# A change to a kernel

A Trainium2 kernel in raw Bass. Each change is traced through the code before it is run; then its result is given, and at the end why.

## The inputs

From the reference program:

~~~python
D_MODEL = 1024
BATCH = 1
SEQ = 256
DEPTH = 2
CHUNK = 64
Q_BLOCK = 128
EPS = 1e-6
HEAD_DIM = 64
FOX_HEADS = 8
FOX_W = FOX_HEADS * HEAD_DIM
SB_HEADS = 8
SB_W = SB_HEADS * HEAD_DIM
MLA_HEADS = 8
MLA_Q_RANK = 384
MLA_KV_RANK = 256
MLA_NOPE = 64
MLA_ROPE = 32
MLA_V = 64
MLA_W = MLA_HEADS * MLA_V
ROPE_BASE = 10000.0
N_BRANCH = 3
D_FF = -(-8 * D_MODEL // (3 * 256)) * 256
SPLIT_WIDTHS = (3 * FOX_W, FOX_HEADS, MLA_Q_RANK, MLA_KV_RANK, MLA_ROPE, 3 * SB_W, N_BRANCH * D_MODEL)
IN_WIDTH = int(sum(SPLIT_WIDTHS))
SPLIT_POINTS = [int(p) for p in np.cumsum(SPLIT_WIDTHS)[:-1]]
GRID_W = 64
CTX_LEN = 256
NEG_INF = -1e30
NA_HEADS = 8
NA_HEAD_DIM = 64
NA_WIDTH = NA_HEADS * NA_HEAD_DIM
NA_KH = 8
NA_KW = 16
SGU_GROUPS = 8
SGU_WIDTH = D_MODEL - NA_WIDTH
SGU_GROUP_DIM = SGU_WIDTH // SGU_GROUPS
SGU_CHUNK = 128
HYB_IN = 3 * NA_WIDTH + 2 * SGU_WIDTH
RET_HEADS = 8
RET_QK_DIM = D_MODEL // RET_HEADS
RET_V_DIM = 2 * RET_QK_DIM
RET_CHUNK = 128
D_FF_2 = 2816
def setup_inputs(seed=0):
    out = dict(first_inputs(seed))
    for name, value in second_inputs(seed + 1).items():
        if name != "x":
            out[name + "_2"] = value
    return out
def setup_inputs(seed=0):
    import zlib
    import numpy as np
    out = dict(_drawn_inputs(seed))
    spreads = {}
    factors = {'b_ada': 3.357,
     'g_mla_q': 8.0,
     'g_mla_kv': 4.997,
     'na_rpb_2': 27.712,
     'ffn_conv_b_2': 5.203,
     'sgu_b_2': 2.843}
    for name, (base, spread) in spreads.items():
        noise = np.random.default_rng([zlib.crc32(name.encode()), seed]).standard_normal(out[name].shape)
        drawn = base * np.exp(spread * noise) if base else spread * noise
        out[name] = __import__('jax').numpy.asarray(drawn.astype(out[name].dtype))
    for name, factor in factors.items():
        out[name] = (out[name] * factor).astype(out[name].dtype)
    return out
~~~

## The kernel

This version passes the check below. Parts that the changes do not touch are left out, as marked.

~~~python
from contextlib import ExitStack
import numpy as np
import concourse.bass as bass
from concourse import mybir
F32 = mybir.dt.float32
F32R = mybir.dt.float32r
BF16 = mybir.dt.bfloat16
I32 = mybir.dt.int32
ACT = mybir.ActivationFunctionType
ALU = mybir.AluOpType
AX = mybir.AxisListType
P = 128
T = 256
D = 1024
KD = D // P
DEPTH = 2
H = 8
DH = 64
W = H * DH
WT = W // P
N_BRANCH = 3
MLA_Q, MLA_KV, ROPE = 384, 256, 32
KQ, KKV = MLA_Q // P, MLA_KV // P
DFF = 2816
FT = DFF // P
EPS = 1e-6
NEG = -1e30
N_ADA = 6 * KD
N_COND = 3
ADA_EARLY = 2 * KD
ADA_FIRST_PARTS = 8
# ... lines 32 to 34 left out
TILES_PER_PANEL = 8
PANEL = TILES_PER_PANEL * TILE
RING = 7
BANKS = 8
SIGMAS = 11
LAG = 2
# ... lines 41 to 50 left out
T2 = 2 * T
CONV = 3
GRID, WIN = 64, 16
# ... lines 54 to 61 left out
MISC = {}
for _name, _n in (("g_final", KD), ("gn_g", RVT), ("log_decay", 2 * H)):
    MISC[_name] = (sum(n for _, n in MISC.values()), _n)
N_MISC = sum(n for _, n in MISC.values())
# ... lines 66 to 79 left out
    chunk = np.where(j // 64 <= p // 64, 0.0, NEG)
# ... lines 81 to 85 left out
    first = np.clip(p % GRID - WIN // 2, 0, GRID - WIN)
# ... lines 87 to 108 left out
    at, out = 0, {}
# ... lines 110 to 128 left out
    at = np.cumsum([0, fox, H, mq, mkv, ROPE, 3 * W, 3 * D])
# ... lines 130 to 164 left out
    w, w_out = stationary(i["ffn_w_in_2"][j]), i["ffn_w_out_2"][j]
    for c, (first, last) in enumerate(parts_of(j)):
# ... lines 167 to 187 left out
        self.sem, self.per_layer = sem, per_layer
# ... lines 189 to 213 left out
def order_block2():
    def ffn(j):
        o = [f"norm{2 + 2 * j}"]
        for c in range(len(parts_of(j))):
# ... lines 218 to 224 stand in the diff
            o += [f"na_score{2 * i + q}" for q in range(2)] if i < H else [f"na_score{H + i}"]
        n = i - 2
# ... lines 227 to 243 left out
def two_blocks(nc, tape, ada_first_in, adas, consts, par1, cond_in, pos_in, x_in, par2_in, misc_in, ctx_in, bias_in,
# ... lines 245 to 248 left out
    ORDER = order_block1()
    GROUP = {name: g for g, name in enumerate(ORDER)}
    ORDER2 = order_block2()
    GROUP2 = {name: g for g, name in enumerate(ORDER2)}
    with ExitStack() as ctx:
        def sb(name, *shape, dt=F32):
            return ctx.enter_context(nc.sbuf_tensor(name, [P, *shape], dt))
        def semaphore(name):
            return ctx.enter_context(nc.semaphore(name))
        def signal(name, per_layer):
            return Signal(semaphore(name), per_layer)
        with nc.sbuf_tensor("ring", [P, RING, PANEL], F32) as ring:
# ... lines 261 to 264 left out
        cst = sb("cst", n_const)
        par1_all = sb("par1_all", DEPTH, N_PAR1)
        par = sb("par", N_PAR1)
        ada_sums = sb("ada_sums", N_ADA, 2)
        mod = sb("mod", N_ADA, 2)
# ... lines 270 to 273 left out
        par2 = sb("par2", DEPTH, N_PAR2)
        misc = sb("misc", N_MISC)
        gains = sb("gains", 4, 2, KD)
        ada_junk = sb("ada_junk", D, dt=BF16)
        ps = ctx.enter_context(nc.psum_tensor("ps", [P, BANKS, 512], F32))
        WORK = 26232
        with nc.sbuf_tensor("work", [P, WORK + (ADA_SLOTS + N_COND) * D], F32) as work:
# ... lines 281 to 295 left out
        def at(a, *shape):
            return shaped(work[:, a:a + int(np.prod(shape))], shape)
        def at_r(a, *shape):
# ... lines 299 to 301 left out
            with ExitStack() as held:
                if a:
                    held.enter_context(nc.sbuf_tensor(f"before_part{parts[0]}", [P, a], F32))
# ... lines 305 to 312 left out
        def const(name):
            a, n = cat[name]
            return cst[:, a:a + n]
# ... lines 316 to 318 left out
        def par2_of(j, name, a=0, n=None):
            first, width = PAR2[name]
            return par2[:, j, first + a:first + a + (width if n is None else n)]
        def misc_of(name):
            first, width = MISC[name]
            return misc[:, first:first + width]
# ... lines 325 to 327 left out
        xt = x[:, :, 0:T]
        sq = x[:, :, T:T2]
        U = place(2, KD, T)
# ... lines 331 to 352 left out
        rstds = [carve(T), keys[:, 0, 0:T], keys[:, 1, 0:T]]
# ... lines 354 to 363 left out
        rstd2 = carve(T2)
# ... lines 365 to 370 left out
        na_qk = carve(2 * WT, T2)
# ... lines 372 to 375 left out
        SGU = place(2 * WT, T2)
# ... lines 377 to 381 left out
        WIDE_SQ, WIDE_Y = BASE2, BASE2 + 12 * D
# ... lines 383 to 395 left out
        DECAY = place(2, 4, T)
# ... lines 397 to 414 left out
        late_sq = at(DECAY + 8 * T, KD, T)
# ... lines 416 to 421 left out
        loaded = {n: semaphore(f"loaded_{n}") for n in ("cst", "par1", "cond", *(f"ada{q}" for q in range(ADA_FIRST_PARTS)),
                                                        "pos", "x", "par2", "misc", "ctx", "na",
                                                        "axial", "dist", "mask")}
# ... lines 425 to 428 left out
        ADA_LATE = N_ADA - ADA_EARLY
        ada_made = signal("ada_made", ADA_LATE + 2 * ADA_EARLY)
        group_done = signal("group_done", len(ORDER))
        mod_made = signal("mod_made", 5)
        squared = signal("squared", 2 * KD)
        log_mean = signal("log_mean", 4)
# ... lines 435 to 437 left out
        u_made = signal("u_made", 2 * KD)
# ... lines 439 to 474 left out
        ffn_whole = signal("ffn_whole", FT)
        hidden_round = signal("hidden_round", FT)
        hidden_made = signal("hidden_made", FT)
        x_ready = signal("x_ready", KD)
# ... lines 479 to 495 left out
        for f in range(KD):
# ... lines 497 to 499 left out
            FREED[f"w_out{f}"], FREED[f"down{f}"] = (x_mixed, f), (x_ready, KD + f)
        for f in range(FT):
# ... lines 502 to 513 stand in the diff
        assert ADA2_BEFORE == 2 * ADA_SLOTS
        def ada2_beside(f):
# ... lines 516 to 523 stand in the diff
        mod2_made = signal("mod2_made", 2 * 10)
        y2_copied = signal("y2_copied", POSTS * KD)
        y2_added = signal("y2_added", 2 * KD)
        y2_squared = signal("y2_squared", POSTS * KD)
# ... lines 528 to 579 left out
        ret_root = signal("ret_root", H)
        ret_normed = signal("ret_normed", H)
# ... lines 582 to 588 stand in the diff
        for f in range(KD):
            FREED2[f"out1_0_{f}"] = (y2_copied, KD + f)
            for c in range(1, 3):
                FREED2[f"out1_{c}_{f}"] = (y2_added, (c - 1) * KD + f)
# ... lines 593 to 610 left out
        for f in range(RVT):
            FREED2[f"ret_g{f}"] = (ret_g_made, f)
        for h in range(H):
            FREED2[f"ret_score{h}_0"], FREED2[f"ret_score{h}_1"] = (ret_decayed, 2 * h), (ret_decayed, 2 * h + 1)
            FREED2[f"ret_o{h}"], FREED2[f"ret_mean{h}"] = (ret_copied, h), (ret_centred, h)
# ... lines 616 to 622 stand in the diff
            return 2 * n + q if n < H else H + n
# ... lines 624 to 630 stand in the diff
            b = (WT, WT + 2, 0, 2)[c]
            return sgu_in[:, b:b + 2, :].rearrange("p a b -> p (a b)")
# ... lines 633 to 640 left out
        READ, READ2 = {}, {}
# ... lines 642 to 644 left out
        def _(sp):
            for s in range(RING):
                if s == 2:
                    sp.wait_ge(loaded[f"ada{ADA_FIRST_PARTS - 1}"], 16)
# ... lines 649 to 668 left out
        def _(pe):
            tile_at = [0]
            base = [0]
            def take(n):
                panel, first = divmod(tile_at[0], TILES_PER_PANEL)
# ... lines 674 to 680 left out
            def linear(dst, moving, ready=None):
                for k, (mr, ml) in enumerate(moving):
# ... lines 683 to 685 left out
                    mm = pe.matmul(dst, lhsT=wl, rhs=mr, start=(k == 0), stop=False)
# ... lines 687 to 689 left out
                    mm = pe.matmul(dst, lhsT=wr, rhs=ml, start=False, stop=(k == len(moving) - 1))
                return mm
            def stream(dsts, blocks, ready=None):
                n = len(blocks[0])
                last = []
                for k in range(n):
# ... lines 696 to 698 left out
                    for b, dst in enumerate(dsts):
                        xr, xl = blocks[b][k]
                        mm = pe.matmul(dst, lhsT=xr, rhs=wl, start=(k == 0), stop=False)
                        if ends and b == len(dsts) - 1:
                            mm.then_inc(panel_used, 1)
                        pe.matmul(dst, lhsT=xr, rhs=wr, start=False, stop=False)
                        mm = pe.matmul(dst, lhsT=xl, rhs=wr, start=False, stop=(k == n - 1))
# ... lines 706 to 710 left out
            for l in range(DEPTH):
                base[0], tile_at[0] = l * PANELS_1, 0
                uk = pairs(u_r, u_l, KD)
                def open_bank(name):
                    START[name] = tile_at[0] // TILES_PER_PANEL
                    g = GROUP[name]
# ... lines 717 to 726 stand in the diff
                        pe.wait_ge(*sig(n, l))
                        mm = pe.matmul(dst, lhsT=const("ones"), rhs=part, start=(k == 0), stop=(k == len(parts) - 1))
                    mm.then_inc(group_done.sem, 1)
                def rows(h):
                    return slice(64 * (h % 2), 64 * (h % 2) + 64)
                def project(name, moving, ready=None):
                    linear(open_bank(name)[:, 0:T], moving, ready).then_inc(group_done.sem, 1)
                    READ[name] = tile_at[0] // TILES_PER_PANEL
                def values(branch, src_r, src_l, n_k):
                    names = [f"{branch}_v{b}" for b in range(2)]
                    blocks = [pairs(src_r, src_l, n_k, slice(b * P, (b + 1) * P)) for b in range(2)]
# ... lines 738 to 745 stand in the diff
                values("fox", u_r, u_l, KD)
# ... lines 747 to 765 left out
                def score(s):
# ... lines 767 to 769 left out
                    if b == 0:
                        pe.wait_ge(*qk_made(WT + t, l))
                        pe.wait_ge(*cum_made(0, l))
                        for q0, c0, n in ((0, 0, P), (P, P, T)):
                            pe.matmul(dst[:, c0:c0 + n], lhsT=fox_qk[r, t, q0:q0 + P], rhs=fox_qk[r, WT + t, 0:n],
                                      start=True, stop=False)
                            mm = pe.matmul(dst[:, c0:c0 + n], lhsT=const("ident")[0:H, h:h + 1].to_broadcast([H, P]),
                                           rhs=neg_cum[0:H, 0:n], start=False, stop=True)
                    elif b == 1:
# ... lines 779 to 781 left out
                        for q0, c0, n in ((0, 0, P), (P, P, T)):
                            pe.matmul(dst[:, c0:c0 + n], lhsT=mla_q[r, t, q0:q0 + P], rhs=mla_k[r, t, 0:n],
                                      start=True, stop=False)
                            mm = pe.matmul(dst[:, c0:c0 + n], lhsT=q_rope[rr, rt, q0:q0 + P], rhs=k_rope[rr, 0:n],
                                           start=False, stop=True)
                    else:
                        pe.wait_ge(*qk_made(3 * WT + t, l))
                        pe.matmul(dst[:, 0:T], lhsT=sb_qk[r, WT + t, 0:P], rhs=sb_qk[r, t, 0:T], start=True, stop=True)
                        mm = pe.matmul(dst[:, T:3 * P], lhsT=sb_qk[r, WT + t, P:T], rhs=sb_qk[r, t, P:T],
                                       start=True, stop=True)
                    mm.then_inc(group_done.sem, 1)
                def by_keys(s):
                    b, h = divmod(s, H)
                    dst = open_bank(f"keys{s}")
                    if b < 2:
                        pe.wait_ge(*probs_made(2 * s + 1, l))
                        for c in range(3):
                            mm = pe.transpose(dst[:, c * P:(c + 1) * P], probs[:, s % 3, c * P:(c + 1) * P],
                                              const("ident"))
                    else:
# ... lines 802 to 805 left out
                        mm = pe.matmul(dst[:, T:3 * P], lhsT=const("after"), rhs=keep[:, T:3 * P],
                                       start=True, stop=True)
                    mm.then_inc(group_done.sem, 1)
                def weighted_values(s):
# ... lines 810 to 820 left out
                    pe.matmul(dst[:, P:T], lhsT=v[:, 1, cols], rhs=keys[:, s % 2, T:3 * P], start=False, stop=True)\
                        .then_inc(group_done.sem, 1)
                for i in range(STEPS + 3):
# ... lines 824 to 833 left out
                    if 2 <= i < STEPS + 2:
# ... lines 835 to 846 stand in the diff
                START2[name] = tile_at[0] // TILES_PER_PANEL
                g = GROUP2[name]
                if g >= BANKS:
                    freed, n = FREED2[ORDER2[g - BANKS]]
                    pe.wait_ge(*freed(n))
                return bank2(name)
            def project2(name, moving, ready=None):
                n = moving[0][0].shape[-1]
                linear(open2(name)[:, 0:n], moving, ready).then_inc(group2_done.sem, 1)
                READ2[name] = tile_at[0] // TILES_PER_PANEL
            def stat2(name, sig, m, src, n):
                dst = open2(name)[:, 0:n]
                for k in range(KD):
                    pe.wait_ge(*sig(m * KD + k))
                    mm = pe.matmul(dst, lhsT=const("ones"), rhs=src[:, k, 0:n], start=(k == 0), stop=(k == KD - 1))
                mm.then_inc(group2_done.sem, 1)
            def values2(names, ready=None):
                blocks = [pairs(u2_r, u2_l, KD, slice(b * P, (b + 1) * P)) for b in range(4)]
                for mm in stream([open2(n) for n in names], blocks, ready):
                    mm.then_inc(group2_done.sem, 1)
                READ2[names[-1]] = tile_at[0] // TILES_PER_PANEL
            def feed_forward2(j):
# ... lines 869 to 874 left out
                for c, (first, last) in enumerate(parts_of(j)):
# ... lines 876 to 879 left out
                    for f in range(KD):
# ... lines 881 to 888 stand in the diff
                project2(f"na_qk{f}", uk)
# ... lines 890 to 892 left out
            pe.wait_ge(loaded["na"], 16 * 3)
            for t in range(WT):
                dst = open2(f"mix{t}")
                for b in range(4):
                    for g in range(2):
                        c0 = (2 * t + g) * DH
                        mm = pe.matmul(dst[64 * g:64 * g + 64, b * P:(b + 1) * P], lhsT=sgu_in[:, WT + b, c0:c0 + DH],
                                       rhs=sgu_w[:, 2 * t + g, :], start=True, stop=True)
                mm.then_inc(group2_done.sem, 1)
            values2([f"na_v{b}" for b in range(4)])
            def na_scores(n):
# ... lines 904 to 914 left out
                for q in range(2):
                    mm = pe.matmul(dst[:, q * T:(q + 1) * T], lhsT=q_t[:, T + q * P:T + (q + 1) * P], rhs=k_t[:, T:T2],
                                   start=True, stop=True)
                mm.then_inc(group2_done.sem, 1)
            def na_by_keys(n):
                for q in range(2):
# ... lines 921 to 923 left out
                    for k in range(4 if n < H else 2):
                        c = k * P if n < H else k * T + q * P
                        mm = pe.transpose(dst[:, c:c + P], na_probs[:, n % 3, q, k * P:(k + 1) * P], const("ident"))
# ... lines 927 to 1005 left out
        def _(act):
# ... lines 1007 to 1037 left out
            for l in range(DEPTH):
                base[0] = l * PANELS_1
                def finished(name):
                    act.wait_ge(*done(name, l))
                    if name in READ:
                        round_panels(READ[name] + RING)
# ... lines 1044 to 1048 left out
                def queries_keys(branch, dst, beside=None):
                    for f in range(2 * WT):
                        if beside is not None:
                            beside(f)
                        act.wait_ge(*done(f"{branch}_qk{f}", l))
# ... lines 1054 to 1060 stand in the diff
                    act.wait_ge(*log_mean(which, l))
                    act.activation(dst, dst, ACT.Exp, scale=-0.5).then_inc(rstd_made.sem, 1)
                def load_ada(t):
                    if t >= ADA_SLOTS:
# ... lines 1065 to 1074 stand in the diff
                    .then_inc(fox_soft.sem, 1)
                act.wait_ge(*fox_soft(0, l))
                act.activation(fox_l[0:H, :], fox_l[0:H, :], ACT.Exp, scale=-1.0).then_inc(fox_soft.sem, 1)
                act.wait_ge(*fox_soft(1, l))
                act.activation(fox_l[0:H, :], fox_l[0:H, :], ACT.Ln, bias=1.0).then_inc(fox_soft.sem, 1)
# ... lines 1080 to 1082 left out
                for f in range(KQ + KKV):
                    act.wait_ge(*done(f"lat{f}", l))
                    act.activation(latent[:, f, :], bank(f"lat{f}")[:, 0:T], ACT.Copy).then_inc(lat_made.sem, 1)
                    act.activation(sq[:, f, :], bank(f"lat{f}")[:, 0:T], ACT.Square).then_inc(lat_sq.sem, 1)
# ... lines 1087 to 1094 stand in the diff
                        act.activation(lat_r[:, f, :], latent[:, f, :], ACT.Copy).then_inc(lat_round.sem, 1)
                queries_keys("sb", sb_qk, lambda f: round_latent(f - 1) if f else None)
                finished("sb_v1")
                for n, dst in enumerate((mla_q, mla_k)):
                    for f in range(WT):
                        name = f"mla_{'qk'[n]}{f}"
                        act.wait_ge(*done(name, l))
                        act.activation(dst[:, f, :], bank(name)[:, 0:T], ACT.Copy).then_inc(nope_made.sem, 1)
# ... lines 1103 to 1110 left out
                def first_half(s):
                    b, h = divmod(s, H)
                    if b < 2:
                        for q, cols in enumerate(halves):
                            act.wait_ge(*max_made(2 * s + q, l))
                            act.activation(probs[:, s % 3, cols], probs[:, s % 3, cols], ACT.Exp,
                                           bias=neg_max[:, s, q:q + 1], accum_out=sums[:, s, q:q + 1])\
# ... lines 1118 to 1137 left out
                for i in range(STEPS + 3):
# ... lines 1139 to 1156 left out
                    if 2 <= i < STEPS + 2:
# ... lines 1158 to 1160 left out
                            act.wait_ge(*done(f"branch{b - 1}_{KD - 1}", l))
                        act.wait_ge(*done(f"pv{i - 2}", l))
# ... lines 1163 to 1172 stand in the diff
                    act.activation(hidden_r[:, f, :], ffn_h[:, f % 3, :], ACT.Copy).then_inc(hidden_round.sem, 1)
# ... lines 1174 to 1179 stand in the diff
                    sigmoid(ffn_e[:, f % 3, :], bank(f"ffn_gate{f}")[:, 0:T], ffn_soft, f, l)
                    finished(f"ffn_gate{f}")
                    if f >= 1:
# ... lines 1183 to 1190 stand in the diff
            def finished2(name):
                act.wait_ge(*done2(name))
                if name in READ2:
                    round_panels(min(READ2[name] + RING, sum(PANELS_2)))
            def inverse_rms2(name, dst):
                act.wait_ge(*done2(name))
                act.activation(dst, bank2(name)[:, 0:dst.shape[-1]], ACT.Ln, scale=1.0 / D, bias=const("eps"))\
                    .then_inc(log_mean2.sem, 1)
                act.wait_ge(*log_mean2(ROOT[name]))
                act.activation(dst, dst, ACT.Exp, scale=-0.5).then_inc(rstd2_made.sem, 1)
            def load_ada2(t):
                if t >= ADA_SLOTS:
                    act.wait_ge(*ada2_made(ada2_last(t - ADA_SLOTS)))
                act.dma_start(ada_slot(t), adas[DEPTH * N_ADA + t]).then_inc(ada_landed[t % ADA_SLOTS], 16)
            def load_ada2_pair(n):
# ... lines 1206 to 1220 stand in the diff
                    a.then_inc(u2_round.sem, 1)
            def outputs(m, c, n_parts, beside=None):
                for f in range(KD):
                    name = f"out{m}_{c}_{f}"
                    n = T2 if m < 2 else T
                    act.wait_ge(*done2(name))
# ... lines 1227 to 1229 left out
                    if c == n_parts - 1:
# ... lines 1231 to 1233 left out
                        act.activation(YSQ_OF[m][:, f, :], src, ACT.Square).then_inc(y2_squared.sem, 1)
# ... lines 1235 to 1239 left out
            def feed_forward2(j, beside):
# ... lines 1241 to 1243 left out
                def mids(f):
                    for half in range(2):
# ... lines 1246 to 1250 left out
                        act.activation(conv[:, half, f % 2, :], bank2(name)[:, 0:n], ACT.Identity,
                                       bias=par2_of(j, "conv_b", at, 1), scale=par2_of(j, "conv_w", 2 * FT + at, 1))\
# ... lines 1253 to 1260 left out
                def round_hidden(f):
                    g = j * FT + f
                    act.wait_ge(*conv_whole(g))
                    if f >= slots:
                        part = [c for c, (a, b) in enumerate(parts_of(j)) if a <= f - slots < b][0]
                        act.wait_ge(*done2(f"out{1 + 2 * j}_{part}_{KD - 1}"))
                    act.activation(h_r[:, f % slots, :], raw[:, f % 2, :], ACT.Copy).then_inc(hidden2_round.sem, 1)
                for c, (first, last) in enumerate(parts_of(j)):
# ... lines 1269 to 1274 left out
                    if last == FT:
# ... lines 1276 to 1290 stand in the diff
                    act.activation(na_qk[:, f, :], bank2(f"na_qk{f}"), ACT.Copy, scale=DH ** -0.5 if f < WT else 1.0)\
                        .then_inc(na_qk_made.sem, 1)
                    finished2(f"na_qk{f}")
                    if f < ADA2_PAIRS[0]:
                        load_ada2_pair(f)
            def gelu(c):
# ... lines 1297 to 1299 left out
                act.activation(t, part, ACT.Square).then_inc(gelu_sq.sem, 1)
                act.wait_ge(*gelu_in(c))
                act.activation(t, t, ACT.Exp, scale=-2.0 * (2.0 / np.pi) ** 0.5).then_inc(gelu_soft.sem, 1)
                act.wait_ge(*gelu_soft(3 * c))
                act.activation(t, t, ACT.Ln, bias=1.0).then_inc(gelu_soft.sem, 1)
                act.wait_ge(*gelu_soft(3 * c + 1))
                act.activation(t, t, ACT.Exp, scale=-1.0).then_inc(gelu_soft.sem, 1)
# ... lines 1307 to 1321 left out
                    act.activation(ln_rstd, ln_var, ACT.Ln, scale=1.0 / W, bias=const("eps")).then_inc(ln_root.sem, 1)
# ... lines 1323 to 1456 left out
        def _(dve):
# ... lines 1458 to 1499 left out
            dve.memset(ada_sums[:, :, 0:1], 0.0).then_inc(prep.sem, 1)
            dve.wait_ge(*prep(9))
            dve.wait_ge(loaded["x"], 16)
            dve.memset(ada_sums[:, :, 1:2], 0.0).then_inc(x_ready.sem, KD)
# ... lines 1504 to 1509 left out
            dve.tensor_scalar(rope_c[:, :], rope_c[:, :], -2.0, 1.0, ALU.mult, ALU.add).then_inc(prep.sem, 1)
            dve.tensor_scalar(rope_s[:, :], rope_s[:, :], const("rope_sign"), None, ALU.mult).then_inc(prep.sem, 1)
            for t in range(ADA_EARLY):
                ada_product(ada_first[:, t, :], ada_sums[:, t, 0:1], cond[:, 0, :], ada_early,
                            ada_early(t - 1) if t else None, (loaded[f"ada{t * ADA_FIRST_PARTS // ADA_EARLY}"], 16))
# ... lines 1515 to 1520 stand in the diff
                    return t.rearrange("p (a b) -> p a b", b=P)[:, 0:3:2, :]
                def ada(t):
                    landed_t = (ada_landed[t % ADA_SLOTS], l * (N_ADA // ADA_SLOTS * 16) + 16 * (t // ADA_SLOTS + 1))
                    late = t < ADA_LATE
# ... lines 1525 to 1531 left out
                    dve.tensor_tensor(mod[:, first:last, 0], ada_sums[:, first:last, 0], par_of("b_ada")[:, first:last], ALU.add)\
                        .then_inc(mod_made.sem, 1)
                    dve.wait_ge(*mod_made(n, l))
                def gain(dst, g, chunk, n):
                    dve.scalar_tensor_tensor(dst[:, :], mod[:, chunk * KD:(chunk + 1) * KD, 0], 1.0, par_of(g),
                                             ALU.add, ALU.mult).then_inc(mod_made.sem, 1)
# ... lines 1538 to 1700 left out
                for f in range(FT):
# ... lines 1702 to 1708 left out
                    dve.wait_ge(*done(f"ffn_up{f}", l))
                    dve.tensor_tensor(ffn_h[:, slot, :], ffn_gu[:, slot, :], bank(f"ffn_up{f}")[:, 0:T], ALU.mult)\
                        .then_inc(ffn_whole.sem, 1)
                    if f >= 1:
                        hidden_rest(f - 1)
# ... lines 1714 to 1719 stand in the diff
                    dve.scalar_tensor_tensor(xt[:, f, :], bank(f"down{f}")[:, 0:T], mod[:, 5 * KD + f, 0:1], xt[:, f, :],
                                             ALU.mult, ALU.add).then_inc(x_ready.sem, 1)
            def ada2(t):
                landed_t = (ada_landed[t % ADA_SLOTS], DEPTH * (N_ADA // ADA_SLOTS * 16) + 16 * (t // ADA_SLOTS + 1))
                n_cond = ada2_conds(t)
                for c in range(n_cond):
                    n = ada2_last(t) - (n_cond - 1 - c)
                    to = (ADA_EARLY + t) % N_ADA
                    ada_product(ada_slot(t), ada_sums[:, to, c:c + 1], cond[:, 1 + c, :], ada2_made,
                                ada2_made(n - 1) if n else ada_made(ADA_LATE + 2 * ADA_EARLY - 1, DEPTH - 1), landed_t)
# ... lines 1730 to 1759 stand in the diff
                        a.then_inc(scaled2.sem, 1)
                    k = n - LAG
                    if k < 0:
                        continue
                    dve.wait_ge(*u2_round((m - 1) * KD + k))
                    for cols, c in halves_of(m):
                        a = dve.scalar_tensor_tensor(u2_l[:, k, cols], SQ_OF[m][:, k, cols], mod[:, chunk * KD + k, c:c + 1],
                                                     u2_r[:, k, cols].bitcast(F32), ALU.add, ALU.subtract)
# ... lines 1768 to 1774 stand in the diff
                            a = dve.scalar_tensor_tensor(Y_OF[m][:, i, cols], Y_OF[m][:, i, cols], gains[:, kind, c, i:i + 1],
                                                         rstd2[:, cols], ALU.mult, ALU.mult)
# ... lines 1777 to 1781 left out
                    dve.tensor_tensor(x[:, k, 0:n], x[:, k, 0:n], Y_OF[m][:, k, :], ALU.add).then_inc(x2_made.sem, 1)
            def feed_forward2(j, beside):
# ... lines 1784 to 1817 left out
                for c, (first, last) in enumerate(parts_of(j)):
# ... lines 1819 to 1828 left out
                    if c > 0:
                        for f in range(KD):
                            name, y = f"out{1 + 2 * j}_{c}_{f}", Y_OF[1 + 2 * j][:, f, :]
                            ahead2(name)
# ... lines 1833 to 1844 stand in the diff
                b = na_bias[:, q].rearrange("p h (k c) -> p (h k) c", c=GRID)
                dve.tensor_tensor(b, b, const("na_mask").unsqueeze(1).to_broadcast([P, H * ROWS, GRID]), ALU.add)\
                    .then_inc(bias_masked.sem, 1)
            def gelu(c):
                part, t = gelu_part(c), sgu_t[:, c % 2, :]
                dve.wait_ge(*gelu_sq(c))
                dve.tensor_scalar(t, t, 0.044715, 1.0, ALU.mult, ALU.add).then_inc(gelu_poly.sem, 1)
# ... lines 1852 to 2046 left out
    par2 = np.zeros((P, DEPTH, N_PAR2), np.float32)
# ... lines 2048 to 2052 left out
    misc = np.concatenate([feature_major(i["g_final"]), feature_major(i["ret_gn_g_2"][0]),
                           np.broadcast_to(i["ret_log_decay_2"][0].reshape(1, -1), (P, 2 * H))], 1)
# ... lines 2055 to 2083 left out
~~~

## The check

Each version is built for the chip and then run in the instruction-level simulator with its race detector on. The run must end, and the outputs must be finite and agree with the reference within bounds. A version can fail by a data race, a semaphore race, a deadlock, NaN or inf, wrong values, a read of memory that it has not written, or a refusal by the build. The simulator fills memory that was never written with NaN and refuses most reads of bytes that still belong to an earlier tile.

## Change 1, to the kernel above

~~~diff
--- before.py
+++ after.py
@@ -218,7 +218,7 @@
             o += [f"conv{j}_{f}_{n}" for f in made_before(j, c) for n in range(2)]
             o += [f"out{1 + 2 * j}_{c}_{f}" for f in range(KD)]
         return o + [f"post{1 + 2 * j}"]
-    o = ["norm0", "norm1"] + [f"sgu_g{b}" for b in range(4)] + [f"na_qk{f}" for f in range(2 * WT)]
+    o = ["norm1", "norm0"] + [f"sgu_g{b}" for b in range(4)] + [f"na_qk{f}" for f in range(2 * WT)]
     o += [f"sgu_u{f}" for f in range(WT)] + [f"mix{t}" for t in range(WT)] + [f"na_v{b}" for b in range(4)]
     for i in range(2 * H + 3):
         if i < 2 * H:
@@ -502,12 +502,14 @@
             FREED[f"ffn_gate{f}"], FREED[f"ffn_up{f}"] = (ffn_prod, f), (ffn_whole, f)
         LAST_IN_BANK = {GROUP[name] % BANKS: FREED[name] for name in ORDER[-BANKS:]}
         assert all(freed is x_ready for freed, _ in LAST_IN_BANK.values())
+        STAT_BANK, CTX_BANK = GROUP["down0"] % BANKS, GROUP[f"ffn_up{FT - 1}"] % BANKS
         def bank(name):
-            return ps[:, GROUP[name] % BANKS]
+            return ps[:, STAT_BANK if name == "stat_mix" else GROUP[name] % BANKS]
         def done(name, l):
             return group_done(GROUP[name], l)
         NORMS, POSTS = 5, 4
-        ROOT = {name: n for n, name in enumerate(("norm0", "norm1", "post0", "norm2", "post1", "norm3", "post2", "norm4", "post3"))}
+        ROOT = {name: n for n, name in enumerate(("norm1", "norm0", "norm1x", "post0", "norm2", "post1", "norm3", "post2", "norm4", "post3"))}
+        ROOT_MADE = {name: n for n, name in enumerate(("norm1", "norm0", "norm0_root", *(list(ROOT)[2:])))}
         group2_done = signal("group2_done", len(ORDER2))
         ADA2_PAIRS = (6, 9)
         ADA2_BEFORE = N_ADA - 2 * FT
@@ -516,8 +518,10 @@
             return range(ADA_LATE + ADA2_BEFORE + 2 * f, ADA_LATE + ADA2_BEFORE + 2 * f + 2)
         ada2_made = signal("ada2_made", 2 * ADA_LATE + 2 * ADA_EARLY + ADA_LATE)
         squared2 = signal("squared2", NORMS * KD)
-        log_mean2 = signal("log_mean2", NORMS + POSTS)
-        rstd2_made = signal("rstd2_made", NORMS + POSTS)
+        log_mean2 = signal("log_mean2", NORMS + POSTS + 1)
+        rstd2_made = signal("rstd2_made", NORMS + POSTS + 2)
+        lat_power = signal("lat_power", 1)
+        final_x = signal("final_x", KD)
         scaled2 = signal("scaled2", NORMS * KD)
         u2_round = signal("u2_round", (NORMS - 1) * KD)
         u2_made = signal("u2_made", (NORMS - 1) * KD)
@@ -582,7 +586,8 @@
         ret_gated = signal("ret_gated", H)
         ret_round = signal("ret_round", H)
         ret_parted = signal("ret_parted", RVT)
-        FREED2 = {name: (log_mean2, n) for name, n in ROOT.items()}
+        FREED2 = {name: (log_mean2, n) for name, n in ROOT.items() if name != "norm1x"}
+        FREED2["norm0"] = (lat_power, 0)
         for m in range(POSTS):
             for f in range(KD):
                 FREED2[f"out{m}_0_{f}"] = (y2_squared, m * KD + f)
@@ -616,7 +621,7 @@
             FREED2[f"ret_var{h}"] = (ret_log, h)
         assert set(FREED2) == set(ORDER2)
         def bank2(name):
-            return ps[:, GROUP2[name] % BANKS]
+            return ps[:, {"norm0": STAT_BANK, "norm1": CTX_BANK}.get(name, GROUP2[name] % BANKS)]
         def done2(name):
             return group2_done(GROUP2[name])
         def na_part(n, q):
@@ -624,7 +629,9 @@
         def halves_of(m):
             return ((slice(0, T), 0), (slice(T, T2), 1)) if m < 4 else ((slice(0, T), 0),)
         wide_sq, wide_y = at(WIDE_SQ, KD, T2), at(WIDE_Y, KD, T2)
-        SQ_OF = [at(WIDE_SQ, KD, T), at(SGU, KD, T2), wide_sq, wide_sq, late_sq]
+        SQ_OF = [at(SGU, KD, 2, T), at(SGU, KD, T2), wide_sq, wide_sq, late_sq]
+        ctx_sq = at(U + 4 * T, KD, T)
+        lat_log, lat_rstd, lat_inv = rstds
         Y_OF = [wide_y, wide_y, thin_y, thin_y]
         YSQ_OF = [wide_sq, at(U2, KD, T2), ret_q, at(U2, KD, T)]
         def gelu_part(c):
@@ -717,10 +724,36 @@
                     if g >= BANKS:
                         freed, n = FREED[ORDER[g - BANKS]]
                         pe.wait_ge(*freed(n, l))
+                    elif g == STAT_BANK:
+                        pe.wait_ge(*log_mean(0, l))
                     else:
                         freed, n = LAST_IN_BANK[g]
                         pe.wait_ge(*freed(n - KD, l))
                     return bank(name)
+                def stat_part(k):
+                    dst = bank("stat_mix")[:, 0:T]
+                    pe.wait_ge(*squared(k, l + 1))
+                    mm = pe.matmul(dst, lhsT=const("ones"), rhs=sq[:, k, :], start=(k == 0), stop=(k == KD - 1))
+                    if k == KD - 1:
+                        mm.then_inc(group_done.sem, 1)
+                def stat_last(k):
+                    pe.wait_ge(*squared2(KD + k))
+                    mm = pe.matmul(bank2("norm0"), lhsT=const("ones"), rhs=SQ_OF[0][:, k, :, :].rearrange("p a t -> p (a t)"),
+                                   start=(k == 0), stop=(k == KD - 1))
+                    if k == KD - 1:
+                        mm.then_inc(group2_done.sem, 1)
+                def stat_ctx(k):
+                    pe.wait_ge(*ffn_whole(FT - 1, l))
+                    pe.wait_ge(*squared2(k))
+                    mm = pe.matmul(bank2("norm1")[:, 0:T], lhsT=const("ones"), rhs=ctx_sq[:, k, :], start=(k == 0), stop=(k == KD - 1))
+                    if k == KD - 1:
+                        mm.then_inc(group2_done.sem, 1)
+                def stat_mixed(k):
+                    dst = (open_bank("stat_ffn") if k == 0 else bank("stat_ffn"))[:, 0:T]
+                    pe.wait_ge(*squared(KD + k, l))
+                    mm = pe.matmul(dst, lhsT=const("ones"), rhs=sq[:, k, :], start=(k == 0), stop=(k == KD - 1))
+                    if k == KD - 1:
+                        mm.then_inc(group_done.sem, 1)
                 def stat(name, parts):
                     dst = open_bank(name)[:, 0:T]
                     for k, (sig, n, part) in enumerate(parts):
@@ -738,8 +771,13 @@
                     for mm in stream([open_bank(n) for n in names], blocks):
                         mm.then_inc(group_done.sem, 1)
                     READ[names[-1]] = tile_at[0] // TILES_PER_PANEL
-                pe.wait_ge(loaded["cst"], 16)
-                stat("stat_mix", [(squared, k, sq[:, k, :]) for k in range(KD)])
+                if l == 0:
+                    pe.wait_ge(loaded["cst"], 16)
+                    for k in range(KD):
+                        pe.wait_ge(*squared(k))
+                        mm = pe.matmul(bank("stat_mix")[:, 0:T], lhsT=const("ones"), rhs=sq[:, k, :],
+                                       start=(k == 0), stop=(k == KD - 1))
+                    mm.then_inc(group_done.sem, 1)
                 project("fox_f", uk, lambda k: u_made(k, l))
                 for f in range(2 * WT):
                     project(f"fox_qk{f}", uk)
@@ -835,12 +873,22 @@
                         weighted_values(i - 2)
                 for f in range(KD):
                     project(f"w_out{f}", pairs(mix_r, mix_l, KD), (lambda k: mix_made(k, l)) if f == 0 else None)
-                stat("stat_ffn", [(squared, KD + k, sq[:, k, :]) for k in range(KD)])
+                    if f >= LAG:
+                        stat_mixed(f - LAG)
+                for f in range(KD - LAG, KD):
+                    stat_mixed(f)
                 for f in range(FT):
                     project(f"ffn_gate{f}", uk, (lambda k: u_made(KD + k, l)) if f == 0 else None)
                     project(f"ffn_up{f}", uk)
                 for f in range(KD):
                     project(f"down{f}", pairs(hidden_r, hidden_l, FT), (lambda k: hidden_made(k, l)) if f == 0 else None)
+                    if l == DEPTH - 1 and f == 1:
+                        for k in range(KD):
+                            stat_ctx(k)
+                    if f >= LAG:
+                        (stat_part if l < DEPTH - 1 else stat_last)(f - LAG)
+                for f in range(KD - LAG, KD):
+                    (stat_part if l < DEPTH - 1 else stat_last)(f)
                 assert tile_at[0] == TILES_1
             base[0], tile_at[0] = DEPTH * PANELS_1, 0
             def open2(name):
@@ -881,8 +929,6 @@
                         project2(f"out{1 + 2 * j}_{c}_{f}", [(h_r[:, k % slots, :], h_l[:, k % slots, :]) for k in range(first, last)],
                                  (lambda k: hidden2_made(j * FT + first + k)) if f == 0 else None)
                 stat2(f"post{1 + 2 * j}", y2_squared, 1 + 2 * j, YSQ_OF[1 + 2 * j], n)
-            stat2("norm0", squared2, 0, SQ_OF[0], T)
-            stat2("norm1", squared2, 1, SQ_OF[1], T2)
             uk = pairs(u2_r, u2_l, KD)
             values2([f"sgu_g{b}" for b in range(4)], lambda k: u2_made(k))
             for f in range(2 * WT):
@@ -1054,7 +1100,7 @@
                         act.activation(dst[:, f, :], bank(f"{branch}_qk{f}")[:, 0:T], ACT.Copy,
                                        scale=DH ** -0.5 if f < WT else 1.0).then_inc(qk_made.sem, 1)
                         finished(f"{branch}_qk{f}")
-                def inverse_rms(which, name, n):
+                def inverse_rms(which, name, n, l):
                     dst = rstds[which % 3]
                     act.wait_ge(*done(name, l))
                     act.activation(dst, bank(name)[:, 0:T], ACT.Ln, scale=1.0 / n, bias=const("eps")).then_inc(log_mean.sem, 1)
@@ -1065,10 +1111,11 @@
                         act.wait_ge(*ada_made(ada_last(t - ADA_SLOTS), l))
                     act.dma_start(ada_slot(t), adas[l * N_ADA + t])\
                         .then_inc(ada_landed[t % ADA_SLOTS], 16)
-                for k in range(KD):
-                    act.wait_ge(*x_ready(k, l))
-                    act.activation(sq[:, k, :], xt[:, k, :], ACT.Square).then_inc(squared.sem, 1)
-                inverse_rms(0, "stat_mix", D)
+                if l == 0:
+                    for k in range(KD):
+                        act.wait_ge(*x_ready(k))
+                        act.activation(sq[:, k, :], xt[:, k, :], ACT.Square).then_inc(squared.sem, 1)
+                    inverse_rms(0, "stat_mix", D, l)
                 shifted(0, 0)
                 act.wait_ge(*done("fox_f", l))
                 act.activation(fox_l[0:H, :], bank("fox_f")[0:H, 0:T], ACT.Abs, bias=par_of("b_fox")[0:H, :])\
@@ -1087,8 +1134,8 @@
                     finished(f"lat{f}")
                 finished("k_rope")
                 finished("k_swap")
-                inverse_rms(1, "stat_q", MLA_Q)
-                inverse_rms(2, "stat_kv", MLA_KV)
+                inverse_rms(1, "stat_q", MLA_Q, l)
+                inverse_rms(2, "stat_kv", MLA_KV, l)
                 def round_latent(f):
                     if f < KQ + KKV:
                         act.wait_ge(*lat_norm(f, l))
@@ -1163,10 +1210,12 @@
                         act.activation(y_r[r, h // 2, :], bank(f"pv{i - 2}")[r, 0:T], ACT.Copy).then_inc(y_round.sem, 1)
                 round_mix(KD - 1)
                 for k in range(KD):
-                    finished(f"w_out{k}")
                     act.wait_ge(*x_mixed(k, l))
                     act.activation(sq[:, k, :], xt[:, k, :], ACT.Square).then_inc(squared.sem, 1)
-                inverse_rms(3, "stat_ffn", D)
+                    if k < KD - 1:
+                        finished(f"w_out{k}")
+                inverse_rms(3, "stat_ffn", D, l)
+                finished(f"w_out{KD - 1}")
                 shifted(1, 3)
                 def round_hidden(f):
                     act.wait_ge(*ffn_whole(f, l))
@@ -1174,6 +1223,9 @@
                 for f in range(FT):
                     if f < ADA_EARLY:
                         load_ada(ADA_LATE + f)
+                    if l == DEPTH - 1 and f == FT // 2:
+                        act.wait_ge(*u_made(2 * KD - 1, l))
+                        act.dma_start(x[:, :, T:T2], ctx_in).then_inc(loaded["ctx"], 16)
                     act.wait_ge(*done(f"ffn_gate{f}", l))
                     if f >= 3:
                         act.wait_ge(*ffn_prod(f - 3, l))
@@ -1183,8 +1235,42 @@
                         round_hidden(f - 1)
                     finished(f"ffn_up{f}")
                 round_hidden(FT - 1)
-                for f in range(KD):
-                    finished(f"down{f}")
+                if l < DEPTH - 1:
+                    for f in range(KD):
+                        act.wait_ge(*x_ready(f, l + 1))
+                        act.activation(sq[:, f, :], xt[:, f, :], ACT.Square).then_inc(squared.sem, 1)
+                        if f < KD - 1:
+                            finished(f"down{f}")
+                    inverse_rms(0, "stat_mix", D, l + 1)
+                    finished(f"down{KD - 1}")
+                else:
+                    act.wait_ge(loaded["misc"], 16)
+                    act.wait_ge(loaded["ctx"], 16)
+                    for k in range(KD):
+                        act.activation(ctx_sq[:, k, :], x[:, k, T:T2], ACT.Square).then_inc(squared2.sem, 1)
+                    for f in range(KD):
+                        act.wait_ge(*x_ready(f, DEPTH))
+                        act.activation(SQ_OF[0][:, f, 0, :], xt[:, f, :], ACT.Square)
+                        act.activation(SQ_OF[0][:, f, 1, :], xt[:, f, :], ACT.Square,
+                                       scale=misc_of("g_final")[:, f:f + 1]).then_inc(squared2.sem, 1)
+                        if f < KD - 1:
+                            finished(f"down{f}")
+                        if f == 3:
+                            act.wait_ge(*done2("norm1"))
+                            act.activation(rstd2[:, T:T2], bank2("norm1")[:, 0:T], ACT.Ln, scale=1.0 / D, bias=const("eps"))\
+                                .then_inc(log_mean2.sem, 1)
+                            act.wait_ge(*log_mean2(ROOT["norm1"]))
+                            act.activation(rstd2[:, T:T2], rstd2[:, T:T2], ACT.Exp, scale=-0.5).then_inc(rstd2_made.sem, 1)
+                    act.wait_ge(*done2("norm0"))
+                    act.activation(lat_log, bank2("norm0")[:, 0:T], ACT.Ln, scale=1.0 / D, bias=const("eps")).then_inc(log_mean2.sem, 1)
+                    act.wait_ge(*log_mean2(ROOT["norm0"]))
+                    act.activation(lat_inv, lat_log, ACT.Exp, scale=-1.0).then_inc(rstd2_made.sem, 1)
+                    act.activation(lat_rstd, lat_log, ACT.Exp, scale=-0.5).then_inc(rstd2_made.sem, 1)
+                    act.wait_ge(*lat_power(0))
+                    act.activation(rstd2[:, 0:T], lat_inv, ACT.Ln, scale=1.0 / D, bias=const("eps")).then_inc(log_mean2.sem, 1)
+                    act.wait_ge(*log_mean2(ROOT["norm1x"]))
+                    act.activation(rstd2[:, 0:T], rstd2[:, 0:T], ACT.Exp, scale=-0.5).then_inc(rstd2_made.sem, 1)
+                    finished(f"down{KD - 1}")
                 round_panels(PANELS_1 + RING)
                 made[0] = RING
             base[0] = DEPTH * PANELS_1
@@ -1206,15 +1292,15 @@
                 load_ada2(2 * n)
                 load_ada2(2 * n + 1)
             def norm_in(m, ready, chunk):
-                n = T if m in (0, 4) else T2
+                n = T if m == 4 else T2
                 for k in range(KD):
                     act.wait_ge(*ready(k))
                     act.activation(SQ_OF[m][:, k, 0:n], x[:, k, 0:n], ACT.Square).then_inc(squared2.sem, 1)
                 inverse_rms2(f"norm{m}", rstd2[:, 0:n])
-                if chunk is None:
-                    return
+                shifted2(m, chunk)
+            def shifted2(m, chunk):
                 for k in range(KD):
-                    act.wait_ge(*scaled2(m * KD + k))
+                    act.wait_ge(*scaled2((m - 1) * KD + k))
                     for cols, c in halves_of(m):
                         a = act.activation(u2_r[:, k, cols], SQ_OF[m][:, k, cols], ACT.Identity,
                                            bias=mod[:, chunk * KD + k, c:c + 1])
@@ -1276,15 +1362,12 @@
                         round_hidden(FT - 1)
                     outputs(1 + 2 * j, c, len(parts_of(j)))
             act.wait_ge(*x_ready(KD - 1, DEPTH))
-            act.dma_start(x[:, :, T:T2], ctx_in).then_inc(loaded["ctx"], 16)
             act.dma_start(na_bias, bias_in).then_inc(loaded["na"], 16)
             act.dma_start(sgu_w, sgu_w_in).then_inc(loaded["na"], 16)
             act.dma_start(sgu_b, sgu_b_in).then_inc(loaded["na"], 16)
             act.dma_start(rope_c[:, :], axial[:, 0, :]).then_inc(loaded["axial"], 16)
             act.dma_start(rope_s[:, :], axial[:, 1, :]).then_inc(loaded["axial"], 16)
-            norm_in(0, lambda k: x_ready(k, DEPTH), None)
-            act.wait_ge(loaded["ctx"], 16)
-            norm_in(1, lambda k: scaled2(k), 0)
+            shifted2(1, 0)
             def queries_keys():
                 for f in range(2 * WT):
                     act.wait_ge(*done2(f"na_qk{f}"))
@@ -1515,6 +1598,21 @@
             dve.wait_ge(loaded["par1"], 16)
             dve.wait_ge(*prep(13))
             dve.wait_ge(*ada_early(ADA_EARLY - 1))
+            def modulation2(j, first, last, n):
+                dve.tensor_tensor(mod[:, first:last, :], ada_sums[:, first:last, :],
+                                  par2_of(j, "b_ada", first, last - first).unsqueeze(2).to_broadcast([P, last - first, 2]), ALU.add)\
+                    .then_inc(mod2_made.sem, 1)
+                dve.wait_ge(*mod2_made(10 * j + n))
+            def gain2(j, n, last):
+                chunk = (1, 2, 4, 5)[n]
+                for c in range(2):
+                    m, g = mod[:, chunk * KD:(chunk + 1) * KD, c], par2_of(j, "norm_g", n * KD, KD)
+                    if n % 2 == 0:
+                        a = dve.scalar_tensor_tensor(gains[:, n, c, :], m, 1.0, g, ALU.add, ALU.mult)
+                    else:
+                        a = dve.tensor_tensor(gains[:, n, c, :], m, g, ALU.mult)
+                    a.then_inc(mod2_made.sem, 1)
+                dve.wait_ge(*mod2_made(10 * j + last))
             for l in range(DEPTH):
                 before = const("before").unsqueeze(1).to_broadcast([P, 2, P])
                 def diagonals(t):
@@ -1714,6 +1812,12 @@
                     if f < ADA_EARLY:
                         ada(ADA_LATE + f)
                 hidden_rest(FT - 1)
+                if l == DEPTH - 1:
+                    dve.wait_ge(loaded["misc"], 16)
+                    dve.wait_ge(loaded["par2"], 16)
+                    dve.wait_ge(*ada_made(ADA_LATE + 2 * ADA_EARLY - 1, l))
+                    modulation2(0, 0, ADA_EARLY, 0)
+                    gain2(0, 0, 2)
                 for f in range(KD):
                     ahead(f"down{f}", l)
                     dve.wait_ge(*done(f"down{f}", l))
@@ -1730,30 +1834,14 @@
             def ada2_pairs(first, last):
                 for t in range(2 * first, 2 * last):
                     ada2(t)
-            def modulation2(j, first, last, n):
-                dve.tensor_tensor(mod[:, first:last, :], ada_sums[:, first:last, :],
-                                  par2_of(j, "b_ada", first, last - first).unsqueeze(2).to_broadcast([P, last - first, 2]), ALU.add)\
-                    .then_inc(mod2_made.sem, 1)
-                dve.wait_ge(*mod2_made(10 * j + n))
-            def gain2(j, n, last):
-                chunk = (1, 2, 4, 5)[n]
-                for c in range(2):
-                    m, g = mod[:, chunk * KD:(chunk + 1) * KD, c], par2_of(j, "norm_g", n * KD, KD)
-                    if n % 2 == 0:
-                        a = dve.scalar_tensor_tensor(gains[:, n, c, :], m, 1.0, g, ALU.add, ALU.mult)
-                    else:
-                        a = dve.tensor_tensor(gains[:, n, c, :], m, g, ALU.mult)
-                    a.then_inc(mod2_made.sem, 1)
-                dve.wait_ge(*mod2_made(10 * j + last))
             def norm_in(m, kind, chunk):
-                dve.wait_ge(*rstd2_made(ROOT[f"norm{m}"]))
-                if m == 0:
-                    for k in range(KD):
-                        dve.scalar_tensor_tensor(xt[:, k, :], xt[:, k, :], misc_of("g_final")[:, k:k + 1], rstd2[:, 0:T],
-                                                 ALU.mult, ALU.mult).then_inc(scaled2.sem, 1)
-                    return
+                dve.wait_ge(*rstd2_made(ROOT_MADE["norm1x" if m == 1 else f"norm{m}"]))
                 for n in range(KD + LAG):
+                    if m == 1 and n + LAG < KD:
+                        final(n + LAG)
                     if n < KD:
+                        if m == 1:
+                            dve.wait_ge(*final_x(n))
                         for cols, c in halves_of(m):
                             a = dve.scalar_tensor_tensor(SQ_OF[m][:, n, cols], x[:, n, cols], gains[:, kind, c, n:n + 1],
                                                          rstd2[:, cols], ALU.mult, ALU.mult)
@@ -1768,7 +1856,7 @@
                     a.then_inc(u2_made.sem, 1)
             def norm_out(m, kind):
                 n = T2 if m < 2 else T
-                dve.wait_ge(*rstd2_made(ROOT[f"post{m}"]))
+                dve.wait_ge(*rstd2_made(ROOT_MADE[f"post{m}"]))
                 for i in range(KD + 1):
                     if i < KD:
                         for cols, c in halves_of(1 if m < 2 else 4):
@@ -1833,12 +1921,15 @@
                             dve.wait_ge(*done2(name))
                             dve.wait_ge(*(y2_copied(KD + f) if c == 1 else y2_added((c - 2) * KD + f)))
                             dve.tensor_tensor(y, y, bank2(name)[:, 0:n], ALU.add).then_inc(y2_added.sem, 1)
-            dve.wait_ge(loaded["misc"], 16)
-            dve.wait_ge(loaded["par2"], 16)
+            def final(k):
+                dve.scalar_tensor_tensor(xt[:, k, :], xt[:, k, :], misc_of("g_final")[:, k:k + 1], lat_rstd, ALU.mult, ALU.mult)                    .then_inc(final_x.sem, 1)
             dve.wait_ge(*x_ready(KD - 1, DEPTH))
-            modulation2(0, 0, ADA_EARLY, 0)
-            gain2(0, 0, 2)
-            norm_in(0, None, None)
+            dve.wait_ge(*rstd2_made(ROOT_MADE["norm0"]))
+            dve.tensor_tensor(lat_inv, lat_inv, bank2("norm0")[:, T:T2], ALU.mult).then_inc(lat_power.sem, 1)
+            dve.wait_ge(*rstd2_made(ROOT_MADE["norm0_root"]))
+            for k in range(LAG):
+                final(k)
+            dve.wait_ge(loaded["ctx"], 16)
             norm_in(1, 0, 0)
             dve.wait_ge(loaded["na"], 16 * 3)
             for q in range(2):
~~~

### Trace

1. Hunks in order.
- ORDER2 begins `norm1`, `norm0`.
- STAT_BANK and CTX_BANK are new. ROOT gains `norm1x`, and ROOT_MADE is new.
- `log_mean2` and `rstd2_made` grow. `lat_power` and `final_x` are new. FREED2["norm0"] becomes lat_power.
- SQ_OF[0] moves to SGU, and ctx_sq is at U+4T. lat_log, lat_rstd and lat_inv alias rstds.
- PE: the stat matmuls are interleaved with w_out and down.
- ACT: squares move into the down loop, and the ctx DMA moves to f=11 of the last layer.
- ACT and DVE: block 2's first two norms are restructured, and modulation2 and gain2 move before the last downs.

2. Do the new banks collide with the downs? The LAST_IN_BANK assertion has the last eight groups be the downs, one per bank. STAT_BANK is down0's bank. If ffn_up21 stands just before down0, as PE issues them, CTX_BANK is down7's bank. `stat_part(0)` and `stat_last(0)` run after down2 and wait squared(0, l+1) or squared2(8). ACT raises those after `x_ready(0)`, and DVE raises that from its read of down0. The overwrite is ordered.

3. Can down7 overwrite norm1's sums? Its open_bank waits only `ffn_whole(21)`, which says nothing of ACT's read of norm1. PE, however, runs `stat_last(4)` after down6 and before down7, and it waits squared2(12), value 13. ACT's value 13 comes in its f=4 trip, after the f==3 block with `act.wait_ge(*log_mean2(ROOT["norm1"]))`. The Ln has therefore read the bank before down7 starts. The first write, stat_ctx at f=1, waits ffn_whole(21). This closes.

4. Bank reuse in layer 1: stat_mix sits in STAT_BANK. The group with g == STAT_BANK waits log_mean(0,l), the read of stat_mix. The other g<8 wait x_ready(n-8,l). Group 8 presumably waits stat_mix's release, which follows all eight squares and so all eight down reads. If STAT_BANK is 0, that same wait covers it.
In block 2, groups 2 to 7 open without a wait. Their first matmul waits u2_made(0), which lies behind DVE's norm_in(1), lat_power, ACT's Ln of norm0 and x_ready(7). All banks are free by then.

5. Counts. squared: layer 0 has 0..7 and 8..15, then stat_part waits 16+k, and the down loop supplies these. group_done for stat_mix of layer 1 is raised at k=7, after down7: len+1, as `done("stat_mix", 1)` needs. x_ready(f,l+1) is 8(l+1)+f+1, with the memset supplying the first eight. group2_done: norm1 raises it to 1, norm0 to 2, matching GROUP2.
stat_ffn opens at k=0 after w_out2, and its bank predecessor is w_out0, released by x_mixed(0). Its increment comes after w_out7. The counts close.

6. Block 2 counts. squared2: ctx 1..8, lat 9..16, norm2 from 17. log_mean2: norm1 1, norm0 2, norm1x 3, post0 4; ten in all, equal to 5+4+1. rstd2_made: norm1 1, lat_inv 2, lat_rstd 3, norm1x 4, post0 5. ROOT_MADE gives 0, 1, 2, 3, 4 for these, and eleven in all. FREED2 excludes norm1x, so its set assertion holds. scaled2 lost the eight increments of norm0, and shifted2 waits (m-1)*KD+k, so index 0 meets DVE's first increment of m=1. u2_round and u2_made already used m-1.

7. Does interleaving deadlock through the ring? A down takes 22 tiles, 2.75 panels. After `finished("ffn_up21")`, ACT has rounded seven panels beyond that point, and down0 and down1 need 5.5. ACT f=0 needs x_ready(0), then finished(down0) allows 9. down2 needs 8.25 and is reached before stat_last(0). Middle: down5 needs 16.5, and finished(down3) gives 18. Last: down7 needs 22, and finished(down5) already gives 23. PE's stat_ctx needs squared2 up to 8, which ACT gives before its first x_ready wait. ACT f=3 waits done2("norm1"), already issued after down1.

8. ACT now waits for DVE's x_ready(f) before finished(down f). Might DVE's `ahead("down f")` need that later rounding? The body of ahead is left out. START of down f equals READ of down f-1, since no tile is taken between. A bound of START+RING would be met by ACT's preceding finished. The w_out loop has the same structure. The delayed finished(w_out7) and finished(down7) follow waits on PE statistics. In the last layer finished(down7) also follows DVE's lat_power, after DVE's last ahead("down7"). No cycle is printed.

9. ctx DMA into x[:,:,T:T2], the bytes of sq. PE's stat_ffn read was awaited by inverse_rms(3). ACT's shifted and DVE's last subtract are behind u_made(15,l). The DMA waits that, and ACT and DVE both wait loaded["ctx"] 16 before reading. The parallel square of layer 0 into sq is behind the same work through x_ready.

10. ctx_sq overlays u_r blocks 4..7 and u_l blocks 0..3. ACT's loop has waited done of ffn_up21, the last matmul reading U, before writing. SQ_OF[0] in SGU is written while the downs still read hidden_r and hidden_l, and rstd2[T:T2] is written then too. The placements of SGU, carve and hidden are left out, so neither an overlap nor its absence can be shown. lat_rstd and lat_inv lie in keys, whose last attention read is long past. Whether na_bias or u2 overlays keys is also left out.

11. Data. Final norm gives y = x·g·r with r² = exp(-log). lat_inv = r² times the sum of (gx)². ACT then takes Ln(sum/D + eps) and Exp(-0.5·), which is the rms of y. Columns 0:T of norm0 hold x² and T:T2 hold (gx)², as SQ_OF[0]'s two halves. The first of the two ACT squares has no increment. The Trainium skill's PSUM page calls ScalarE's queue strict FIFO, and the printed u2_round idiom likewise raises its semaphore only on the last write of the pair.

12. DVE order: the lat_inv product waits rstd2_made value 2, after ACT's norm0 PSUM read, so the two engines do not read that bank together. It has one PSUM input. final(k) waits lat_rstd, value 3. In norm_in(1), final(2) is in trip 0, final(7) is in trip 5, and each of the first eight trips waits final_x(n). ACT's reads of xt precede done2("norm0"). ctx is awaited. SQ_OF[1] overwrites SQ_OF[0] only after rstd2_made value 4, past PE's norm0.

13. Moved modulation2(0,0,16): ada_sums for chunks 0 and 1 are waited by ada_made's last value of the layer. It writes mod 0..15, while the downs read 40..47, and shifted(0) ended long before. gains[0] is private. misc and par2 are awaited. Their issue is left out, and an issue late in the panel stream would stall ACT, but no printed line shows that.

14. Weighing: every printed count, bank and formula closes. The riskiest new access is norm1's sum in down7's bank. It is closed by stat_last(4)'s squared2 wait behind ACT's log_mean2 wait. What remains is unseen placement (SGU against hidden, keys against block 2 buffers, rstd2) and the unseen body of ahead. If one of these failed, a race would be the likeliest form, then a hang. The forecast is that it passes.

Verdict before the run: it passes the check (chance of passing: 72 in 100).

### Result

The version passed the check. It also gave the right result on a Trainium2 chip.

## Why change 1 passed

A near version failed with a data race:

~~~text
RaceCondition: Single-core race (core 0)
READ(work) without proper synchronization with prior op WRITE(work) which is Activation instruction #1146, but this READ is only synchronized with Activation instructions through #1145.
Prior Instruction I-17719 : ACT Activation wait:S[lat_power]>=1 out=[dt.float32@work_set:[[31352, 128], [1, 256]]] in=[dt.float32@work_set+25088:[[31352, 128], [1, 256]], dt.float32@cst_set+256:[[1347, 128], [1, 1]], 0.0009765625, 0] func=ActivationFunctionType.Ln  update:S[log_mean2]++1
[cut]
~~~

From that version to this one:

~~~diff
--- before.py
+++ after.py
@@ -1836,5 +1836,5 @@
                     ada2(t)
             def norm_in(m, kind, chunk):
-                dve.wait_ge(*rstd2_made(ROOT_MADE[f"norm{m}"]))
+                dve.wait_ge(*rstd2_made(ROOT_MADE["norm1x" if m == 1 else f"norm{m}"]))
                 for n in range(KD + LAG):
                     if m == 1 and n + LAG < KD:
~~~

The easiest place to break is the root that DVE uses for the latent half of norm 1. `rstd2_made` now counts four roots before post0: the context half of `rstd2` (1), `lat_inv` (2), `lat_rstd` (3), and last `rstd2[:, 0:T]` (4). That gives `ROOT_MADE` values of 0 for norm1 and 3 for norm1x.

The near version waited on `ROOT_MADE[f"norm{m}"]`, so for m = 1 it asked for a count of 1. `norm0_root` had already made DVE wait for 3. Nothing then held DVE back from ACT's last two instructions, the Ln and the Exp that write `rstd2[:, 0:T]`.

The message fits. Its write is an `ACT.Ln` that waits `lat_power` at 1 and updates `log_mean2`, which is `act.activation(rstd2[:, 0:T], lat_inv, ACT.Ln, ...)`. ACT instruction #1145, the last one covered, is likely the Exp into `lat_rstd`. The reader is not named; likely it is the first `scalar_tensor_tensor` of `norm_in(1, 0, 0)`, which takes `rstd2[:, cols]`.

Waiting on `"norm1x"` asks for 4, raised by the final Exp. The deciding rule comes from the code's counts and the message: a wait does not order a reader behind an engine's writes issued after the last increment that the wait counts.

The trace in hindsight. The forecast was right. Step 12 decided it, with step 6's counts: 0, 1, 2, 3, 4 for `ROOT_MADE`, and "rstd2_made value 4" before norm 1. Step 12 used that wait to protect `SQ_OF[0]`; it also protects `rstd2[:, 0:T]`, which is what the near version lost. Step 14 named the down7 bank as riskiest instead; its argument in step 3 holds.

Step 11 is false in "which is the rms of y": Exp(-0.5·Ln(v)) gives the reciprocal of the rms.

Steps 8, 10 and 13 rested on left-out lines: the body of `ahead`, the placements of SGU, hidden and `carve`, and the issue of misc and par2. The simulator's pass settles these for the race detector, and the chip gave the right result.

To carry over. When one root is split into several results signalled on one semaphore, check that each reader waits for the count of the last write to every column it reads, not for the first result that carries the old name.
